# A change to a kernel

A Trainium2 kernel in raw Bass. Each change is traced through the code before it is run; then its result is given, and at the end why.

## The inputs

From the reference program:

~~~python
D_MODEL = 2048
BATCH = 1
SEQ = 256
DEPTH = 1
DEC_BATCH = 8
DEC_SEQ = 1
PAST_LEN = 1024
PAGE_SIZE = 128
N_ATTN_HEADS = 16
HEAD_DIM = 64
ATTN_WIDTH = N_ATTN_HEADS * HEAD_DIM
MOBA_BLOCK = 256
MOBA_TOPK = 3
Q_SWEEP = 16
D_INNER = D_MODEL
SSM_HEADDIM = 64
N_SSM_HEADS = D_INNER // SSM_HEADDIM
N_SSM_GROUPS = 8
D_STATE = 128
CONV_WIDTH = 4
CONV_DIM = D_INNER + 2 * N_SSM_GROUPS * D_STATE
SSD_CHUNK = 128
D_FF = -(-8 * D_MODEL // (3 * 256)) * 256
EPS = 1e-6
IN_PROJ_DIM = 3 * ATTN_WIDTH + D_INNER + CONV_DIM + N_SSM_HEADS + 2 * D_MODEL
kernel_name = "moba_mamba2_gated_parallel_decoder_step"
_drawn_inputs = setup_inputs
def setup_inputs(seed: int = 0) -> dict:
    key = jax.random.key(seed)
    ks = jax.random.split(key, 28)
    f32 = jnp.float32
    n_pages = PAST_LEN // PAGE_SIZE
    n_used = DEC_BATCH * n_pages
    n_phys = n_used + (n_used + 3) // 4
    def nrm(k, shape, scale=1.0):
        return scale * jax.random.normal(k, shape, f32)
    def gain(k, n):
        return 1.0 + 0.05 * jax.random.normal(k, (DEPTH, n), f32)
    page_table = jax.random.permutation(ks[6], n_phys)[:n_used].reshape(DEC_BATCH, n_pages).astype(jnp.int32)
    dt0 = jnp.exp(jax.random.uniform(ks[11], (DEPTH, N_SSM_HEADS), f32, math.log(1e-3), math.log(1e-1)))
    dt_bias = dt0 + jnp.log(-jnp.expm1(-dt0))
    a_log = jnp.log(jax.random.uniform(ks[12], (DEPTH, N_SSM_HEADS), f32, 1.0, 16.0))
    return {
        "x_prompt": nrm(ks[0], (BATCH, SEQ, D_MODEL)),
        "x_sample": nrm(ks[1], (DEC_BATCH, DEC_SEQ, D_MODEL)),
        "cache_k": nrm(ks[2], (DEPTH, n_phys, PAGE_SIZE, N_ATTN_HEADS, HEAD_DIM)),
        "cache_v": nrm(ks[3], (DEPTH, n_phys, PAGE_SIZE, N_ATTN_HEADS, HEAD_DIM)),
        "state_conv": nrm(ks[4], (DEPTH, DEC_BATCH, CONV_WIDTH - 1, CONV_DIM)),
        "state_ssm": nrm(ks[5], (DEPTH, DEC_BATCH, N_SSM_HEADS, SSM_HEADDIM, D_STATE), 0.3),
        "page_table": page_table,
        "norm_mix_pre": gain(ks[7], D_MODEL),
        "w_in": nrm(ks[8], (DEPTH, D_MODEL, IN_PROJ_DIM), D_MODEL ** -0.5),
        "conv_w": nrm(ks[9], (DEPTH, CONV_WIDTH, CONV_DIM), CONV_WIDTH ** -0.5),
        "conv_b": nrm(ks[10], (DEPTH, CONV_DIM), 0.01),
        "dt_bias": dt_bias,
        "a_log": a_log,
        "d_skip": 1.0 + 0.05 * jax.random.normal(ks[13], (DEPTH, N_SSM_HEADS), f32),
        "ssm_norm": gain(ks[14], D_INNER),
        "w_attn_out": nrm(ks[15], (DEPTH, ATTN_WIDTH, D_MODEL), ATTN_WIDTH ** -0.5),
        "w_ssm_out": nrm(ks[16], (DEPTH, D_INNER, D_MODEL), D_INNER ** -0.5),
        "w_out": nrm(ks[17], (DEPTH, D_MODEL, D_MODEL), D_MODEL ** -0.5),
        "norm_mix_post": gain(ks[18], D_MODEL),
        "norm_ffn_pre": gain(ks[19], D_MODEL),
        "w_gate": nrm(ks[20], (DEPTH, D_MODEL, D_FF), D_MODEL ** -0.5),
        "w_up": nrm(ks[21], (DEPTH, D_MODEL, D_FF), D_MODEL ** -0.5),
        "w_down": nrm(ks[22], (DEPTH, D_FF, D_MODEL), D_FF ** -0.5),
        "norm_ffn_post": gain(ks[23], D_MODEL),
    }
def setup_inputs(seed=0):
    import zlib
    import numpy as np
    out = dict(_drawn_inputs(seed))
    spreads = {}
    factors = {'conv_b': 3.569}
    for name, (base, spread) in spreads.items():
        noise = np.random.default_rng([zlib.crc32(name.encode()), seed]).standard_normal(out[name].shape)
        drawn = base * np.exp(spread * noise) if base else spread * noise
        out[name] = __import__('jax').numpy.asarray(drawn.astype(out[name].dtype))
    for name, factor in factors.items():
        out[name] = (out[name] * factor).astype(out[name].dtype)
    return out
~~~

## The kernel

This version passes the check below. Parts that the changes do not touch are left out, as marked.

~~~python
import concourse.bass as bass
from concourse import mybir
from contextlib import ExitStack
fp32 = mybir.dt.float32
f32r = mybir.dt.float32r
i32 = mybir.dt.int32
ALU = mybir.AluOpType
ACT = mybir.ActivationFunctionType
AX = mybir.AxisListType
P = 128
D = 2048
KT = D // P
TP = 256
NB = 8
T = TP + NB
HEADS = 16
HD = 64
AW = HEADS * HD
AT = AW // P
SH = 32
NG = 8
NST = 128
XT = 16
CT = XT + 2 * NG
FF = 5632
FT = FF // P
# ... lines 27 to 34 left out
COL_Q, COL_Z, COL_X, COL_DT, COL_GA, COL_GS = 0, 3072, 5120, 9216, 9248, 11296
# ... lines 36 to 38 left out
def bass_hybrid_decoder_layer(nc, a, o):
    ctx = ExitStack()
    with ctx:
        def sem(name):
            return ctx.enter_context(nc.semaphore(name))
        base = (nc.sbuf_base + 63) // 64 * 64
        room = [base]
# ... lines 46 to 56 left out
        ones = keep("ones", [P, P])
# ... lines 58 to 61 left out
        eps = keep("eps", [P, 1])
        zero = keep("zero", [P, 1])
        gains = keep("gains", [P, 5, KT])
# ... lines 65 to 71 left out
        sq = keep("sq", [P, 2, T])
# ... lines 73 to 75 left out
        def at(name, shape, dt, offset):
            n = 4
            for s in shape[1:]:
                n *= s
            assert arena + offset + n <= room_end, (name, arena + offset + n - room_end)
            return nc.alloc_sbuf_tensor_at(name, shape, dt, offset=arena + offset)
        K = 1024
        M0 = (room_end - arena - 16 * K) // 64 * 64
        attn = at("attn", [P, AT, T], fp32, M0)
        tails = at("tails", [P, CT, 3 + NB], fp32, M0 + AT * T * 4)
        state_t = at("state_t", [P, CT, NB, 3], fp32, M0 + 10 * K)
        cmask = at("cmask", [P, 3 * P], fp32, M0 + 13 * K)
        dt_raw = at("dt_raw", [SH, T], fp32, M0 + 14 * K + 512)
        TILE16 = KT * T * 4
        x_hi = at("x_hi", [P, KT, T], f32r, 0)
        x_lo = at("x_lo", [P, KT, T], f32r, TILE16)
        A0 = 2 * TILE16
# ... lines 93 to 95 left out
        xbc = at("xbc", [P, CT, T], fp32, A0)
        A1 = A0 + 2 * TILE16
# ... lines 98 to 110 left out
        assert 12 * T * 4 + 20 * K <= 2 * TILE16
        dt_w = at("dt_w", [SH, 6, T], fp32, A1)
        S0 = A1 - K
        bcrow = at("bcrow", [NB, 2 * NG * P], fp32, S0 + 40 * K)
        xdt = at("xdt", [P, 2, D], fp32, S0 + 8 * K)
        btok = at("btok", [P, 2, NG * P], fp32, S0 + 24 * K)
# ... lines 117 to 122 left out
        cbm = at("cbm", [P, 2, P], fp32, S0 + 46 * K)
        dtok = at("dtok", [P, 2, 2, SH], fp32, S0 + 47 * K)
        acum = at("acum", [P, 2, SH], fp32, S0 + 47 * K + 512)
        dend = at("dend", [P, 2, SH], fp32, S0 + 47 * K + 768)
        cdec = at("cdec", [P, SH], fp32, S0 + 48 * K)
        hfin = at("hfin", [P, 2, P], fp32, S0 + 48 * K + 128)
        expand = at("expand", [SH, D], fp32, A1 + 7 * K)
        crow = at("crow", [3 + NB, CONVC], fp32, A1)
# ... lines 131 to 136 stand in the diff
        F0 = A1 + TILE16
        kv = at("kv", [P, 4, AW], fp32, F0)
        vm = at("vm", [P, AW], fp32, F0)
        qb = at("qb", [P, 2, AW], fp32, F0 + 16 * K)
# ... lines 141 to 147 stand in the diff
        stx = at("stx", [P, 4, P], fp32, W0 + 4 * K)
        assert W0 + 6 * K <= M0
        own_v = at("own_v", [NB, AW], fp32, M0 + 10 * K)
# ... lines 151 to 156 stand in the diff
        x1 = at("x1", [P, KT, T], fp32, A0 + TILE16)
        xtok2 = at("xtok2", [P, 3, D], fp32, F0 + TILE16)
        g_hi = at("g_hi", [P, FT, T], f32r, A0)
        g_lo = at("g_lo", [P, FT, T], f32r, A0 + FT * T * 4)
        glu = at("glu", [P, 3, 2, T], fp32, A0 + 2 * FT * T * 4)
        fo = at("fo", [P, KT, T], fp32, 0)
        x2 = at("x2", [P, KT, T], fp32, TILE16)
        ytok = at("ytok", [P, 3, D], fp32, A0)
        gemm_ps = [ctx.enter_context(nc.psum_tensor(f"gemm{n}", [P, 512], fp32)) for n in range(4)]
        side = [ctx.enter_context(nc.psum_tensor(f"side{n}", [P, 512], fp32)) for n in range(4)]
        q_row = nc.dram_tensor("q_row", [NB, AW], fp32, kind="Internal").ap()
        bc_row = nc.dram_tensor("bc_row", [NB, 2, NG * P], fp32, kind="Internal").ap()
# ... lines 169 to 185 left out
        ph_qkv = Phase([w_in], COL_Q, KT, 12, x_hi, x_lo)
        ph_dt = Phase([w_in], COL_DT, KT, 1, x_hi, x_lo, per=1)
        ph_xbc = Phase([w_in], COL_X, KT, 16, x_hi, x_lo)
        ph_gs = Phase([w_in], COL_GS, KT, 8, x_hi, x_lo)
        ph_ga = Phase([w_in], COL_GA, KT, 8, x_hi, x_lo)
        ph_z = Phase([w_in], COL_Z, KT, 8, x_hi, x_lo)
        ph_ao = Phase([w_ao], 0, AT, 8, a_hi, a_lo, per=4)
        ph_so = Phase([w_so], 0, KT, 8, x_hi, x_lo)
        ph_o = Phase([w_o], 0, KT, 8, m_hi, m_lo)
        ph_ff = Phase([w_g, w_u], 0, KT, 44, x_hi, x_lo)
        ph_dn = Phase([w_d], 0, FT, 8, g_hi, g_lo)
        loaded = [sem(f"loaded{s}") for s in range(RING)]
        free_out = [sem("free_out0"), sem("free_out1")]
        (hi_done, lo_done, mm_done, consts_in, pages_in, state_in, consts_made, x_in, x_tr, x_cp, nrm_sq, nrm_mm,
         nrm_sd, nrm_rs, h_mul, h_hi, h_lo, tok_tr, tok_out, cst_tr, cst_cp, qk_staged, v_staged, s_mm, s_masked,
# ... lines 201 to 204 left out
         st_new, st_prod, st_sum, ysam_done, z_tanh, u_done, un_sq, un_mm, un_sd, un_rs, un_mul, own_in, own_mul,
         own_sum, own_put, k_mul, k_red, sel_mm, sel_dve, max_tr, max_dve, max_mm, p_sub, p_exp, p_sum, p_mm,
         p_rcp, p_done, v_mm, v_cp, u_hi, u_lo, a_hi_done, a_lo_done, ao_sum, ao_hi, ao_lo, x1_done, x1_out,
         x1_in, ff_tanh, ff_hi, ff_lo, y2_done, y_tr, y_cp, y_out, cs_out, y_cp2, o_scaled, f_scaled, qb_in, pz_done, vm_done) = [sem(n) for n in (
            "hi_done lo_done mm_done consts_in pages_in state_in consts_made x_in x_tr x_cp nrm_sq nrm_mm "
            "nrm_sd nrm_rs h_mul h_hi h_lo tok_tr tok_out cst_tr cst_cp qk_staged v_staged s_mm s_masked "
# ... lines 211 to 214 left out
            "ysam_done z_tanh u_done un_sq un_mm un_sd un_rs un_mul own_in own_mul own_sum own_put k_mul "
            "k_red sel_mm sel_dve max_tr max_dve max_mm p_sub p_exp p_sum p_mm p_rcp p_done v_mm v_cp u_hi "
            "u_lo a_hi_done a_lo_done ao_sum ao_hi ao_lo x1_done x1_out x1_in ff_tanh ff_hi ff_lo y2_done "
# ... lines 218 to 222 left out
        st_out = [sem(f"st_out{s}") for s in range(2)]
        CONSTS = 13 + 5 + NB
        def wait(eng, s, v):
            if not isinstance(v, int) or v > 0:
                eng.wait_ge(s, v)
        def then(eng, ins, s, v):
            ins.then_inc(s, 1)
            eng.wait_ge(s, v)
# ... lines 231 to 236 left out
        def blocks(eng, ph, step, evac=None, before=None, side_work=None):
            n = 2 * ph.loads
            def previous(i, j):
                par = (ph.pair0 + j - 1) % 2
                evac(ph.per * i + j - 1, par, (ph.pair0 + j - 1 - par) // 2 + ph.per // 2 * i)
            def body(i, first):
                for j in range(ph.per):
                    for q in range(n):
                        step(i, j, q, j * n + q)
                        if q == ph.lag - 1 and j == 0:
                            first()
                        elif q == ph.lag - 1 and evac:
                            previous(i, j)
                        if side_work:
                            side_work(i, j * n + q)
            body(0, before or (lambda: None))
            if ph.iters > 1:
                with eng.Fori(1, ph.iters) as i:
                    body(i, (lambda: previous(i, 0)) if evac else (lambda: None))
            end = ph.pairs - 1
            par = (ph.pair0 + end) % 2
            return (lambda: evac(end, par, (ph.pair0 + end - par) // 2)) if evac else None
# ... lines 259 to 264 left out
        def one(t, k):
            return t[:, bass.ds(k, 1)].rearrange("p o t -> p (o t)")
# ... lines 267 to 271 left out
        def earlier(i, m, lag, per):
            i, m = (i - 1, m - lag + per) if m < lag else (i, m - lag)
            return None if isinstance(i, int) and i < 0 else (i, m)
# ... lines 275 to 283 left out
        def _(sp):
# ... lines 285 to 308 left out
            with nc.allow_non_contiguous_dma(reason="per-channel vectors"):
                for n, g in enumerate(("norm_mix_pre", "norm_mix_post", "norm_ffn_pre", "norm_ffn_post", "ssm_norm")):
                    sp.dma_start(gains[:, n, :], vec(a[g][0])).then_inc(consts_in, 16)
# ... lines 312 to 346 left out
            sp.wait_ge(y_done, 2 * NG)
            sp.wait_ge(fin_out, 16 * NG)
# ... lines 349 to 387 left out
            def state_store(i, m):
                dst = state_rows(ho, 2 * i + m // 4, m % 4)
                sp.wait_ge(st_sum, 8 * i + m + 1)
                sp.dma_start(dst, st[:, m % 2]).then_inc(st_out[m % 2], 16)
            def state_load(i, m):
# ... lines 393 to 395 left out
                wait(sp, st_out[m % 2], 16 * (4 * i + m // 2))
# ... lines 397 to 421 left out
            for s in range(2):
                sp.wait_ge(st_out[s], 16 * 2 * NB)
            sp.wait_ge(ct_out, 32)
            sp.wait_ge(ao_lo, KT)
# ... lines 426 to 433 left out
            sp.wait_ge(mm_done, block_no(ph_dn, 0, 0))
# ... lines 435 to 443 left out
        def _(gp):
# ... lines 445 to 475 left out
            for b in range(NB):
                ins = gp.affine_select(out=hmask[:, :], in_=hmask[:, :], compare_op=ALU.not_equal, fill=1.0,
                                       base=-HEADS * b, pattern=[[-1, HEADS]], channel_multiplier=1)
                made_one(ins)
            assert made[0] == CONSTS
            for par in range(2):
                gp.wait_ge(free_out[par], none_free(ph_qkv)[par])
# ... lines 483 to 488 left out
            def stage_v(i):
                wait(gp, pv_mm, 2 * i)
                gp.tensor_copy(v_head[:, :, :], vtok[:, :, bass.ds(P * i, P)]).then_inc(v_staged, 1)
            def conv_pair(i, j):
                base = (ph_xbc.pair0 + j) // 2 * 2 + 2 * i
                for n in range(2):
                    t = 4 * i + 2 * j + n
                    wait(gp, conv_step, 4 * t - 4)
                    gp.tensor_copy(news(conv_in, n)[:, :, 0:3],
                                   state_t[:, bass.ds(t, 1)].rearrange("p o b w -> p (o b) w")).then_inc(conv_st, 1)
                for n in range(2):
                    t = 4 * i + 2 * j + n
                    gp.wait_ge(free_out[(ph_xbc.pair0 + j) % 2], base + n + 1)
# ... lines 502 to 523 left out
            for g in range(NG):
# ... lines 525 to 530 left out
                gp.tensor_tensor(out=by_head(xw[:, :]), in0=by_head(xw1[:, 0]), in1=w, op=ALU.mult).then_inc(xwf_done, 1)
            gp.wait_ge(y_done, 2 * NG)
            gp.wait_ge(fin_mm, NG)
            gp.wait_ge(fin_out, 16 * NG)
# ... lines 535 to 537 left out
            then(gp, gp.affine_select(out=expand[:, :], in_=expand[:, :], compare_op=ALU.is_ge, fill=0.0,
                                      base=HD - 1, pattern=[[-1, D]], channel_multiplier=HD), ex_made, 3)
            def k_times_q(i):
                for n in range(2):
                    b = 2 * i + n
                    gp.wait_ge(qb_in, 16 * b + 16)
                    for g in range(NPG):
                        s = g % 4
                        gp.wait_ge(kv_in[s], 16 * (2 * b + g // 4 + 1))
                        gp.tensor_tensor(out=kv[:, s], in0=kv[:, s], in1=qb[:, n], op=ALU.mult).then_inc(k_mul, 1)
# ... lines 548 to 551 left out
            def place_p(b):
# ... lines 553 to 557 left out
                gp.tensor_copy(pz[:, :, bass.ds(HEADS * b, HEADS)], cols).then_inc(pz_done, 1)
# ... lines 559 to 563 left out
        def _(act):
            def func(out, in_, f=ACT.Copy, **kw):
                return nc.scalar.activation(out, in_, f, **kw)
# ... lines 567 to 579 left out
            def root(n):
                act.wait_ge(nrm_mm, KT * (n + 1))
                wait(act, nrm_rs, n)
                func(stat[:, :], side[3][:, 0:T], ACT.Sqrt, bias=eps[:, 0:1], scale=1.0 / D).then_inc(nrm_sd, 1)
            def x_hi_from(src, n):
                for k in range(KT):
                    act.wait_ge(h_mul, KT * n + k + 1)
                    func(x_hi[:, k, :], src[:, k, :]).then_inc(h_hi, 1)
# ... lines 588 to 595 left out
            def qkv_evac(pr, par, gen):
                for n in range(2):
                    act.wait_ge(mm_done, last_block(ph_qkv, pr, n))
                    func(one(qkv, 2 * pr + n), gemm_ps[2 * par + n][:, 0:T]).then_inc(free_out[par], 1)
# ... lines 600 to 602 left out
            last = blocks(act, ph_qkv, hi_of(ph_qkv), qkv_evac)
            last = blocks(act, ph_dt, hi_of(ph_dt), dt_evac, last)
# ... lines 605 to 622 left out
            def attn_out(i):
                act.wait_ge(pv_mm, 2 * i + 2)
                func(attn[:, bass.ds(i, 1), 0:TP].rearrange("p o t -> p (o t)"), side[3][:, 0:TP]).then_inc(attn_cp, 1)
            def attn_act(i, qq):
                if qq == 1 and not (isinstance(i, int) and i == 0):
                    attn_out(i - 1)
                if qq in (4, 5):
# ... lines 630 to 632 left out
                    for m, cols in enumerate((slice(0, P), slice(P, 3 * P))):
                        ins = func(att_s[:, x, cols], att_s[:, x, cols], ACT.Exp, scale=SCALE,
                                   bias=att_st[:, x, 2 + m:3 + m], accum_out=att_st[:, x, 4 + m:5 + m])
# ... lines 636 to 641 left out
            last = blocks(act, ph_xbc, hi_of(ph_xbc), conv_evac, None, attn_act)
            last()
            attn_out(AT - 1)
            act.wait_ge(free_out[ph_dt.pair0 % 2], none_free(ph_dt)[ph_dt.pair0 % 2])
            then(act, func(dt_w[:, 0, :], dt_raw[:, :], ACT.Abs, bias=heads_c[:, 0:1]), dt_act, 1)
            then(act, func(dt_w[:, 1, :], dt_w[:, 0, :], ACT.Exp, scale=-1.0), dt_act, 2)
            then(act, func(dt_w[:, 2, :], dt_w[:, 1, :], ACT.Ln, bias=1.0), dt_act, 3)
            then(act, func(heads_c[:, 2:3], heads_c[:, 1:2], ACT.Exp), dt_act, 4)
# ... lines 650 to 664 left out
            for s in range(2 * NG):
# ... lines 666 to 678 left out
            fin_copy(NG - 1)
            act.wait_ge(y_mm, 2 * NG)
            act.wait_ge(m_done, 2 * NG)
            act.wait_ge(xw_done, 2 * NG)
# ... lines 683 to 691 left out
            def gate_evac(ph, gate):
                def evac(pr, par, gen):
                    for n in range(2):
                        act.wait_ge(mm_done, last_block(ph, pr, n))
                        func(one(gate, 2 * pr + n), gemm_ps[2 * par + n][:, 0:T], ACT.Tanh, scale=0.5)\
# ... lines 697 to 699 left out
            last = blocks(act, ph_gs, hi_of(ph_gs), gate_evac(ph_gs, gate_s))
            last = blocks(act, ph_ga, hi_of(ph_ga), gate_evac(ph_ga, gate_a), last)
            last()
            act.wait_ge(p_sub, 1)
            func(sc[:, :, :, :], sc[:, :, :, :], ACT.Exp, scale=SCALE).then_inc(p_exp, 1)
            def z_evac(pr, par, gen):
                for n in range(2):
# ... lines 707 to 709 left out
                    func(sq[:, n, :], gemm_ps[2 * par + n][:, 0:T], ACT.Tanh, scale=0.5).then_inc(z_tanh, 1)
            def state_act(i, m):
# ... lines 712 to 714 left out
                for t in range(4):
                    ins = func(stx[:, t, :], bc[:, s, 0, (t // 2) * P:(t // 2 + 1) * P],
                               scale=xdts[:, 4 * r + t, bass.ds(b, 1)])
                ins.then_inc(stx_done, 1)
            act.wait_ge(sx_mul, 1)
            blocks(act, ph_z, hi_of(ph_z), z_evac, None, state_act)()
            act.wait_ge(v_cp, 1)
            act.wait_ge(attn_cp, AT)
            for k in range(AT):
                func(a_hi[:, k, :], attn[:, k, :]).then_inc(a_hi_done, 1)
            act.wait_ge(mm_done, block_no(ph_ao, 0, 0))
# ... lines 726 to 740 stand in the diff
                    act.wait_ge(ao_sum, t + 1)
                    func(one(m_hi, t), one(gate_s, t), scale=0.5).then_inc(ao_hi, 1)
            def copy_evac(ph, dst):
                def evac(pr, par, gen):
                    for n in range(2):
                        act.wait_ge(mm_done, last_block(ph, pr, n))
# ... lines 747 to 753 stand in the diff
            root(1)
            root(2)
            act.wait_ge(mm_done, block_no(ph_ff, 0, 0))
            x_hi_from(mo, 1)
            def ff_evac(pr, par, gen):
                if par == ph_ff.pair0 % 2:
                    for n in range(2):
                        act.wait_ge(mm_done, last_block(ph_ff, pr, n))
                        func(glu[:, 0, n, :], gemm_ps[2 * par + n][:, 0:T], ACT.Tanh, scale=0.5).then_inc(ff_tanh, 1)
                else:
                    for n in range(2):
                        act.wait_ge(free_out[par], 2 * gen + n + 1)
                        func(one(g_hi, pr - 1 + n), glu[:, 2, n, :]).then_inc(ff_hi, 1)
            blocks(act, ph_ff, hi_of(ph_ff), ff_evac)()
            blocks(act, ph_dn, hi_of(ph_dn), copy_evac(ph_dn, fo))()
# ... lines 769 to 773 left out
        def _(dve):
            v = nc.vector
            def mul(out, x, y):
                return v.tensor_tensor(out, x, y, ALU.mult)
            def stt(out, x, scalar, y, op0, op1):
                return v.scalar_tensor_tensor(out=out, in0=x, scalar=scalar, in1=y, op0=op0, op1=op1)
            def lo_of(ph):
                def step(i, j, q, qq):
# ... lines 782 to 784 left out
                    v.tensor_tensor(w_lo[:, w, 0:kts], raw[:, s, 0:kts, n * P:(n + 1) * P],
                                    w_hi[:, w, 0:kts].bitcast(fp32), ALU.subtract).then_inc(lo_done, 1)
                return step
            def squares(src, n, ready=None):
                for k in range(KT):
                    if ready:
                        dve.wait_ge(ready[0], ready[1] + k + 1)
                    wait(dve, nrm_mm, KT * n + k - 1)
                    mul(sq[:, k % 2, :], src[:, k, :], src[:, k, :]).then_inc(nrm_sq, 1)
            def scale_by_norm(dst, src, n, gain, done):
                dve.wait_ge(nrm_sd, n + 1)
                then(dve, v.reciprocal(stat_r[:, :], stat[:, :]), nrm_rs, n + 1)
                for k in range(KT):
                    ins = stt(dst[:, k, :], src[:, k, :], gains[:, gain, k:k + 1], stat_r[:, :], ALU.mult, ALU.mult)
                    ins.then_inc(*done)
            def x_lo_from(src, hi, lo, done, n, count):
                for k in range(count):
                    dve.wait_ge(done[0], n + k + 1)
                    v.tensor_tensor(lo[:, k, :], src[:, k, :], hi[:, k, :].bitcast(fp32), ALU.subtract)\
# ... lines 804 to 807 left out
            x_lo_from(xT, x_hi, x_lo, (h_hi, h_lo), 0, KT)
            blocks(dve, ph_qkv, lo_of(ph_qkv))
            blocks(dve, ph_dt, lo_of(ph_dt))
# ... lines 811 to 813 left out
            def conv_evac(pr, par, gen):
                for n in range(2):
                    t = 2 * pr + n
                    k = [conv_k[:, w, bass.ds(t, 1)] for w in range(4)]
                    dve.wait_ge(free_out[par], 2 * gen + n + 1)
                    then(dve, v.tensor_scalar(conv_out[:, n, :], conv_in[:, n, 0:CW], k[0], conv_bias[:, bass.ds(t, 1)],
                                              ALU.mult, ALU.add), conv_step, 4 * t + 1)
                    for w in range(1, 4):
                        then(dve, stt(conv_out[:, n, 0:CW], conv_in[:, n, w:w + CW], k[w],
                                      conv_out[:, n, 0:CW], ALU.mult, ALU.add), conv_step, 4 * t + 1 + w)
                for n in range(2):
                    t = 2 * pr + n
                    dve.wait_ge(conv_tanh, t + 1)
                    x = one(xbc, t)
                    stt(x[:, 0:TP], conv_th[:, n, 0:TP], 1.0, conv_out[:, n, 0:TP], ALU.add, ALU.mult)
                    new = [z[:, n, TP + 3:TP + 3 + 4 * NB - 3:4] for z in (conv_th, conv_out)]
                    stt(x[:, TP:T], new[0], 1.0, new[1], ALU.add, ALU.mult).then_inc(xbc_done, 1)
            def attn_dve(i, qq):
                if qq in (3, 4):
# ... lines 833 to 835 left out
                    then(dve, v.tensor_tensor(att_s[:, x, :], side[x][:, 0:3 * P], cmask[:, :], ALU.add),
# ... lines 837 to 839 left out
                    then(dve, ins, s_max, 2 * i + x + 1)
                    v.tensor_scalar(att_st[:, x, 2:4], att_st[:, x, 0:2], -SCALE, None, ALU.mult).then_inc(s_nmax, 1)
                if qq in (5, 6):
                    x = qq - 5
                    dve.wait_ge(s_exp, 2 * i + x + 1)
                    then(dve, v.reciprocal(att_st[:, x, 6:8], att_st[:, x, 4:6]), s_rcp, 2 * i + x + 1)
                    for m, cols in enumerate((slice(0, P), slice(P, 3 * P))):
                        ins = v.tensor_scalar(att_s[:, x, cols], att_s[:, x, cols], att_st[:, x, 6 + m:7 + m], None,
                                              ALU.mult)
                    ins.then_inc(s_norm, 1)
            blocks(dve, ph_xbc, lo_of(ph_xbc), conv_evac, None, attn_dve)()
            dve.wait_ge(tail_cp, CT)
            dve.wait_ge(dt_act, 4)
            then(dve, v.tensor_scalar(dt_w[:, 3, :], dt_raw[:, :], heads_c[:, 0:1], 0.0, ALU.add, ALU.max), dt_dve, 1)
            then(dve, v.tensor_tensor(dt_w[:, 4, :], dt_w[:, 3, :], dt_w[:, 2, :], ALU.add), dt_dve, 2)
            then(dve, v.tensor_scalar(dt_w[:, 5, :], dt_w[:, 4, :], heads_c[:, 2:3], -1.0, ALU.mult, ALU.mult),
                 dt_dve, 3)
            dve.wait_ge(dt_tr, 1)
            then(dve, v.tensor_copy(dtok[:, :, :, :].rearrange("p k c h -> p (k c h)"), side[0][:, 0:P]), dt_tok, 1)
            dve.wait_ge(dt_sum, 1)
            then(dve, v.tensor_copy(acum[:, :, :].rearrange("p c h -> p (c h)"), side[1][:, 0:2 * SH]), dt_ac, 1)
            v.tensor_tensor(dend[:, :, :].rearrange("p c h -> p (c h)"), side[1][:, 2 * SH:4 * SH],
                            acum[:, :, :].rearrange("p c h -> p (c h)"), ALU.subtract).then_inc(dt_ac, 1)
            for n in range(12):
                c, m = n // 6, n % 6
                if m < 4:
                    dve.wait_ge(xb_tr, n + 1)
                    w = dtok[:, 0, c, 8 * m:8 * m + 8].unsqueeze(2).to_broadcast([P, 8, HD])
                    v.tensor_tensor(xdt[:, c, m * 512:(m + 1) * 512].rearrange("p (h d) -> p h d", d=HD),
                                    side[n % 4][:, :].rearrange("p (h d) -> p h d", d=HD), w, ALU.mult)\
                        .then_inc(xb_cp[0], 1)
            def ssd_seg(s):
# ... lines 872 to 874 left out
                for h in range(4):
                    ins = v.tensor_scalar(seg[:, c, h * P:(h + 1) * P], side[c][:, h * P:(h + 1) * P],
                                          acum[:, c, 4 * g + h:4 * g + h + 1], 0.0, ALU.subtract, ALU.min)
                ins.then_inc(seg_done, 1)
                dve.wait_ge(cb_mm, s + 1)
                mul(cbm[:, c, :], side[2 + c][:, 0:P], upper[:, :]).then_inc(cbm_done, 1)
            def ssd_y(s):
                g, c = s // 2, s % 2
                dve.wait_ge(y_mm, s + 1)
                for t in range(2):
                    x = xbc[:, 2 * g + t, c * P:(c + 1) * P]
                    ins = stt(x, x, dskip[:, 2 * g + t:2 * g + t + 1], gemm_ps[c][:, t * P:(t + 1) * P],
                              ALU.mult, ALU.add)
                ins.then_inc(y_done, 1)
            ssd_seg(0)
            for s in range(2 * NG):
                g, c = s // 2, s % 2
                if s + 1 < 2 * NG:
# ... lines 893 to 895 left out
                mul(seg[:, c, :].rearrange("p (h i) -> p h i", h=4), dec[:, c, :].rearrange("p (h i) -> p h i", h=4),
                    cbm[:, c, :].unsqueeze(1).to_broadcast([P, 4, P])).then_inc(m_done, 1)
                if c == 1:
                    dve.wait_ge(cx_exp, g + 1)
                    cx = cexp[:, :].rearrange("p (h i) -> p h i", h=4)
                    mul(cx, cx, xbc[:, XT + NG + g, P:2 * P].unsqueeze(1).to_broadcast([P, 4, P])).then_inc(cx_done, 1)
                if s:
                    ssd_y(s - 1)
            ssd_y(2 * NG - 1)
            dve.wait_ge(ex_cp, 1)
            mul(xdts[:, :, :], xbc[:, 0:XT, TP:T], scal[:, :, 0:NB]).then_inc(sx_mul, 1)
            dve.wait_ge(own_in, 48)
            qk = own_qk[:, 0, :]
            then(dve, mul(qk, qk, own_qk[:, 1, :]), own_mul, 1)
            then(dve, v.tensor_reduce(out=m_w[0:NB, 0, 0:HEADS], in_=qk.rearrange("p (h d) -> p h d", d=HD), axis=AX.X,
                                      op=ALU.add), own_sum, 1)
            then(dve, v.tensor_copy(sc[:, NPG], dmask[:, :].unsqueeze(2).to_broadcast([P, NB, HEADS])), own_sum, 2)
# ... lines 913 to 915 left out
            def k_sum(b, g):
                dve.wait_ge(k_mul, NPG * b + g + 1)
                v.tensor_reduce(out=sc[:, g, bass.ds(b, 1), :].rearrange("p o h -> p (o h)"),
# ... lines 919 to 928 left out
            blocks(dve, ph_gs, lo_of(ph_gs), None, None, k_sums(ph_gs))
            blocks(dve, ph_ga, lo_of(ph_ga), None, None, k_sums(ph_ga))
# ... lines 931 to 934 left out
            def sel(ins):
                step[0] += 1
                then(dve, ins, sel_dve, step[0])
# ... lines 938 to 947 left out
            sel(v.tensor_scalar(rest, m_w[:, 3, :], -1.0, 1.0, ALU.mult, ALU.add))
            for n in (2, 1):
                sel(v.tensor_tensor(eq, m_w[:, n, :], low, ALU.is_equal))
                sel(mul(m_w[:, n, :], eq, rest))
                sel(v.tensor_tensor(rest, rest, m_w[:, n, :], ALU.subtract))
            for n in range(NBLK):
                drop = (rest if n == 0 else m_w[:, n, :]).unsqueeze(1).to_broadcast([P, 2, P])
                sel(stt(scp[:, 2 * n:2 * n + 2], drop, NEG, scp[:, 2 * n:2 * n + 2], ALU.mult, ALU.add))
# ... lines 956 to 958 left out
            then(dve, v.tensor_reduce(out=m_w[:, 6, 0:1], in_=side[2][:, 0:P], axis=AX.X, op=ALU.max), max_dve, 2)
            v.tensor_scalar(m_w[:, 7, :], ident[:, :], m_w[:, 6, 0:1], None, ALU.mult).then_inc(max_dve, 1)
            dve.wait_ge(max_mm, 1)
            every = [P, NPG + 1, P]
            v.tensor_tensor(scp, scp, side[3][:, 0:P].unsqueeze(1).to_broadcast(every), ALU.subtract).then_inc(p_sub, 1)
# ... lines 964 to 967 left out
            then(dve, v.reciprocal(m_w[:, 9, :], side[0][:, 0:P]), p_rcp, 1)
            mul(scp, scp, m_w[:, 9, :].unsqueeze(1).to_broadcast(every)).then_inc(p_done, 1)
            def z_evac(pr, par, gen):
                for n in range(2):
                    t = 2 * pr + n
                    dve.wait_ge(z_tanh, t + 1)
                    then(dve, stt(tmp[:, n, :], sq[:, n, :], 1.0, gemm_ps[2 * par + n][:, 0:T], ALU.add, ALU.mult),
                         free_out[par], 2 * gen + n + 1)
                    x = one(xbc, t)
                    v.tensor_copy(one(zs, t), tmp[:, n, TP:T])
                    stt(x[:, 0:TP], tmp[:, n, 0:TP], 0.5, x[:, 0:TP], ALU.mult, ALU.mult).then_inc(u_done, 1)
            def state_step(i, m):
                b, r, s, n = 2 * i + m // 4, m % 4, m % 2, 8 * i + m
                dve.wait_ge(stx_done, n + 1)
                for t in range(4):
                    ins = stt(st[:, s, t, :], st[:, s, t, :], scal[:, 4 * r + t, bass.ds(NB + b, 1)], stx[:, t, :],
                              ALU.mult, ALU.add)
                then(dve, ins, st_new, n + 1)
                cb = bc[:, s, 1, :].rearrange("p (g n) -> p g n", g=2).unsqueeze(2).to_broadcast([P, 2, 2, P])
                then(dve, mul(stx[:, :, :].rearrange("p (g t) n -> p g t n", g=2),
                              st[:, s].rearrange("p (g t) n -> p g t n", g=2), cb), st_prod, n + 1)
                v.tensor_reduce(out=ysam[:, 4 * r:4 * r + 4, bass.ds(b, 1)].rearrange("p t o -> p (t o)"),
                                in_=stx[:, :, :], axis=AX.X, op=ALU.add).then_inc(st_sum, 1)
            blocks(dve, ph_z, lo_of(ph_z), z_evac, None, state_step)()
            dve.wait_ge(v_mm, NB * NPG + 1)
            for n in range(2):
                own = hmask[:, 8 * n:8 * n + 8].unsqueeze(2).to_broadcast([P, 8, HD])
                v.tensor_tensor(vm[:, n * 512:(n + 1) * 512].rearrange("p (h d) -> p h d", d=HD),
                                side[n][:, :].rearrange("p (h d) -> p h d", d=HD), own, ALU.mult).then_inc(vm_done, 1)
            dve.wait_ge(u_done, KT)
            dve.wait_ge(st_sum, 4 * NB)
            xn = xbc[:, 0:XT, TP:T]
            then(dve, mul(xn, xn, dskip[:, :].unsqueeze(2).to_broadcast([P, XT, NB])), ysam_done, 1)
            then(dve, v.tensor_tensor(xn, xn, ysam[:, :, :], ALU.add), ysam_done, 2)
            then(dve, mul(xn, xn, zs[:, :, :]), ysam_done, 3)
            then(dve, v.tensor_scalar(xn, xn, 0.5, None, ALU.mult), ysam_done, 4)
# ... lines 1004 to 1031 stand in the diff
                    dve.wait_ge(mm_done, last_block(ph_ao, pr, n))
                    stt(t, t, 1.0, gemm_ps[2 * par + n][:, 0:T], ALU.add, ALU.mult).then_inc(free_out[par], 1)
            def so_evac(pr, par, gen):
                for n in range(2):
                    t = 2 * pr + n
                    ga, gs = one(gate_a, t), one(gate_s, t)
                    dve.wait_ge(mm_done, last_block(ph_so, pr, n))
                    then(dve, stt(gs, gs, 1.0, gemm_ps[2 * par + n][:, 0:T], ALU.add, ALU.mult),
                         free_out[par], 2 * gen + n + 1)
                    v.tensor_tensor(gs, gs, ga, ALU.add).then_inc(ao_sum, 1)
                for n in range(2):
                    t = 2 * pr + n
                    dve.wait_ge(ao_hi, t + 1)
# ... lines 1045 to 1052 stand in the diff
                dve.wait_ge(free_out[par], none_free(ph_o)[par])
            squares(mo, 1)
            scale_by_norm(mo, mo, 1, 1, (o_scaled, 1))
            for k in range(KT):
                dve.wait_ge(x_cp, KT + k + 1)
                dve.wait_ge(o_scaled, k + 1)
                v.tensor_tensor(x1[:, k, :], x1[:, k, :], mo[:, k, :], ALU.add).then_inc(x1_done, 1)
            squares(x1, 2, (x1_done, 0))
            scale_by_norm(mo, x1, 2, 2, (h_mul, 1))
            x_lo_from(mo, x_hi, x_lo, (h_hi, h_lo), KT, KT)
            def ff_evac(pr, par, gen):
                other = 1 - par
                if par == ph_ff.pair0 % 2:
                    for n in range(2):
                        dve.wait_ge(ff_tanh, pr + n + 1)
                        stt(glu[:, 1, n, :], glu[:, 0, n, :], 1.0, gemm_ps[2 * par + n][:, 0:T], ALU.add, ALU.mult)\
                            .then_inc(free_out[par], 1)
                else:
                    for n in range(2):
                        dve.wait_ge(mm_done, last_block(ph_ff, pr, n))
                        dve.wait_ge(free_out[other], 2 * (gen - ph_ff.pair0 % 2) + n + 1)
                        stt(glu[:, 2, n, :], glu[:, 1, n, :], 0.5, gemm_ps[2 * par + n][:, 0:T], ALU.mult, ALU.mult)\
                            .then_inc(free_out[par], 1)
                    for n in range(2):
                        t = pr - 1 + n
                        dve.wait_ge(ff_hi, t + 1)
                        v.tensor_tensor(one(g_lo, t), glu[:, 2, n, :], one(g_hi, t).bitcast(fp32), ALU.subtract)\
                            .then_inc(ff_lo, 1)
            dve.wait_ge(x1_out, 16)
            blocks(dve, ph_ff, lo_of(ph_ff), ff_evac)()
            blocks(dve, ph_dn, lo_of(ph_dn))
            for par in range(2):
                dve.wait_ge(free_out[par], none_free(ph_dn)[par])
# ... lines 1086 to 1089 left out
                dve.wait_ge(f_scaled, k + 1)
                v.tensor_tensor(x2[:, k, :], x2[:, k, :], fo[:, k, :], ALU.add).then_inc(y2_done, 1)
            for n in range(1, 12, 2):
                dve.wait_ge(y_tr, n + 1)
                v.tensor_copy(*y_dst(n)).then_inc(y_cp2, 1)
        @block.tensor
        def _(pe):
            mm = nc.tensor.matmul
# ... lines 1098 to 1104 stand in the diff
                    if q == 0:
                        wait(pe, free_out[par], 2 * ((ph.pair0 + j) // 2 + ph.per // 2 * i))
                    pe.wait_ge(lo_done, block_no(ph, i, qq) + 1)
                    w = (2 * ph.load0 + qq) % RING
# ... lines 1109 to 1114 stand in the diff
                    ins.then_inc(mm_done, 1)
                return step
            def x_turns(src, n0):
                for k in range(KT):
                    if n0:
                        wait(pe, x_cp, n0 + k - 3)
                    else:
                        wait(pe, x_cp, k - 3)
# ... lines 1123 to 1126 left out
            def norm_sums(n, out):
                for k in range(KT):
                    pe.wait_ge(nrm_sq, KT * n + k + 1)
                    mm(out[:, 0:T], ones[:, :], sq[:, k % 2, :], start=(k == 0), stop=(k == KT - 1)).then_inc(nrm_mm, 1)
            pe.wait_ge(consts_made, 3)
            pe.wait_ge(x_in, 48)
            x_turns(xtok, 0)
            pe.wait_ge(x_cp, KT)
            norm_sums(0, side[3])
            pe.wait_ge(state_in, 16)
            pe.wait_ge(nrm_sd, 1)
            for n in range(8):
                wait(pe, cst_cp, n - 3)
                for u in range(4):
# ... lines 1141 to 1148 stand in the diff
                pe.wait_ge(free_out[par], none_free(ph_dt)[par])
            for n in range(14):
                wait(pe, tok_cp[n % 2], (n - 4) // 2 + 1)
                if n < 8:
                    for u in range(4):
                        src = qkv[:, AT * (1 + n // 4) + 4 * (n % 2) + u, (n // 2) % 2 * P:((n // 2) % 2 + 1) * P]
                        ins = turn(side[n % 4][:, u * P:(u + 1) * P], src)
                else:
# ... lines 1157 to 1161 left out
            def attn_pe(i, qq):
                if qq in (0, 1):
# ... lines 1164 to 1168 left out
                    mm(side[x][:, 0:P], q[:, 0:P], k[:, 0:P], start=True, stop=True)
                    mm(side[x][:, P:3 * P], q[:, P:TP], k[:, 0:TP], start=True, stop=True).then_inc(s_mm, 1)
# ... lines 1171 to 1177 left out
                if qq == 7:
                    pe.wait_ge(v_staged, i + 1)
                    wait(pe, attn_cp, i)
                    for x in range(2):
                        pe.wait_ge(pt_cp, 2 * i + x + 1)
                        rows = slice(x * HD, (x + 1) * HD)
                        mm(side[3][rows, 0:TP], v_head[:, 0, rows], att_pt[:, x, 0:TP], start=True, stop=False)
                        mm(side[3][rows, P:TP], v_head[:, 1, rows], att_pt[:, x, TP:3 * P], start=False, stop=True)\
                            .then_inc(pv_mm, 1)
            def xbc_step(ph):
                step = mm_of(ph)
# ... lines 1189 to 1193 left out
            blocks(pe, ph_xbc, xbc_step(ph_xbc))
            pe.wait_ge(dt_dve, 3)
            pe.wait_ge(attn_cp, AT)
# ... lines 1197 to 1203 left out
            for w, m in enumerate((upper, ones)):
                for c in range(2):
                    ins = mm(side[1][:, (2 * w + c) * SH:(2 * w + c + 1) * SH], m[:, :], dtok[:, 1, c, :],
# ... lines 1207 to 1214 left out
            for n in range(12):
                c, m = n // 6, n % 6
                copied(n - 4)
                for u in range(4):
                    ins = turn(side[n % 4][:, u * P:(u + 1) * P], xbc[:, 4 * m + u, c * P:(c + 1) * P])
# ... lines 1220 to 1222 left out
            def ssd_rc(s):
# ... lines 1224 to 1227 left out
                for h in range(4):
                    ins = mm(side[c][:, h * P:(h + 1) * P], dtok[:, 1, c, 4 * g + h:4 * g + h + 1].to_broadcast([P, P]),
# ... lines 1230 to 1232 left out
                mm(side[2 + c][:, 0:P], xbc[:, XT + g, c * P:(c + 1) * P], xbc[:, XT + NG + g, c * P:(c + 1) * P],
                   start=True, stop=True).then_inc(cb_mm, 1)
            ssd_rc(0)
            for s in range(2 * NG):
                g, c = s // 2, s % 2
                if s + 1 < 2 * NG:
                    ssd_rc(s + 1)
                if c == 0:
                    pe.wait_ge(xw_done, 2 * g + 1)
                    wait(pe, ht_cp, g)
                    mm(gemm_ps[2][:, 0:256], btok[:, 0, g * P:(g + 1) * P], xw1[:, 0, :], start=True, stop=True)\
# ... lines 1244 to 1249 left out
                for h in range(4):
                    out = gemm_ps[c][(h % 2) * HD:(h % 2 + 1) * HD, (h // 2) * P:(h // 2 + 1) * P]
                    ins = mm(out, xdt[:, c, (4 * g + h) * HD:(4 * g + h + 1) * HD], seg[:, c, h * P:(h + 1) * P],
                             start=True, stop=(c == 0))
                    if c:
                        ins = mm(out, hT0[:, h * HD:(h + 1) * HD], cexp[:, h * P:(h + 1) * P], start=False, stop=True)
                ins.then_inc(y_mm, 1)
                if c:
# ... lines 1258 to 1260 left out
                    for t in range(2):
                        out, cols = gemm_ps[3][:, t * P:(t + 1) * P], slice(t * P, (t + 1) * P)
                        mm(out, xw[:, cols], btok[:, 0, g * P:(g + 1) * P], start=True, stop=False)
                        ins = mm(out, xw1[:, 1, cols], btok[:, 1, g * P:(g + 1) * P], start=False, stop=True)
                    ins.then_inc(fin_mm, 1)
            pe.wait_ge(seg_done, 2 * NG)
            pe.wait_ge(cx_exp, NG)
            pe.wait_ge(cbm_done, 2 * NG)
            for n in range(4):
                for u in range(4):
                    ins = turn(side[n][0:NB, u * P:(u + 1) * P], xbc[:, XT + 4 * n + u, TP:T])
# ... lines 1272 to 1275 left out
            for t in range(XT):
                ins = mm(side[0][:, t * 2 * NB:(t + 1) * 2 * NB], expand[:, t * P:(t + 1) * P], dt_w[:, 3, 0:2 * NB],
# ... lines 1278 to 1286 left out
            pe.wait_ge(y_done, 2 * NG)
            pe.wait_ge(fin_cp, NG)
            blocks(pe, ph_gs, mm_of(ph_gs))
            blocks(pe, ph_ga, mm_of(ph_ga))
            pe.wait_ge(ct_cp, 8)
            pe.wait_ge(k_red, NB * NPG)
            for n in range(2):
                ins = mm(side[n][:, :], ones[:, :], sc[:, 4 * n:4 * n + 4].rearrange("p g b h -> p (g b h)"),
# ... lines 1295 to 1299 left out
            mm(side[3][:, 0:P], ones[:, :], m_w[:, 7, :], start=True, stop=True).then_inc(max_mm, 1)
            pe.wait_ge(p_sum, 1)
            mm(side[0][:, 0:P], ones[:, :], m_w[:, 8, :], start=True, stop=True).then_inc(p_mm, 1)
            pe.wait_ge(p_done, 1)
            def v_page(i, m):
# ... lines 1305 to 1308 left out
                for n in range(2):
                    ins = mm(side[n][:, :], pz[:, g, :], kv[:, g % 4, n * 512:(n + 1) * 512],
                             start=(isinstance(i, int) and i == 0 and m == 0), stop=False)
# ... lines 1312 to 1316 left out
            pe.wait_ge(p_done, 1)
            blocks(pe, ph_z, mm_of(ph_z), None, None, z_side)
            for n in range(2):
                ins = mm(side[n][:, :], sc[0:NB, NPG].rearrange("p b h -> p (b h)"), own_v[:, n * 512:(n + 1) * 512],
                         start=False, stop=True)
            ins.then_inc(v_mm, 1)
            pe.wait_ge(vm_done, 2)
# ... lines 1324 to 1342 stand in the diff
            pe.wait_ge(x_cp, 2 * KT)
# ... lines 1344 to 1353 stand in the diff
            pe.wait_ge(nrm_sd, 4)
            for n in range(12):
                m = n // 3
                wait(pe, (y_cp, y_cp2)[n % 2], (n - 4) // 2 + 1)
                c = n % 3
                for u in range(4):
                    out = side[n % 4][0:(P if c < 2 else NB), u * P:(u + 1) * P]
# ... lines 1361 to 1386 left out
~~~

## The check

Each version is built for the chip and then run in the instruction-level simulator with its race detector on. The run must end, and the outputs must be finite and agree with the reference within bounds. A version can fail by a data race, a semaphore race, a deadlock, NaN or inf, wrong values, a read of memory that it has not written, or a refusal by the build. The simulator fills memory that was never written with NaN and refuses most reads of bytes that still belong to an earlier tile.

## Change 1, to the kernel above

~~~diff
--- before.py
+++ after.py
@@ -131,6 +131,7 @@
         scal = at("scal", [P, XT, 2 * NB], fp32, M0 + 14 * K)
         xdts = at("xdts", [P, XT, NB], fp32, M0 + 15 * K)
         ysam = at("ysam", [P, XT, NB], fp32, M0 + 15 * K + 512)
+        un = at("un", [P, 4, T], fp32, M0 + 10 * K)
         zs = at("zs", [P, XT, NB], fp32, M0 + AT * T * 4)
         gate_s = at("gate_s", [P, KT, T], fp32, A0 + TILE16)
         gate_a = at("gate_a", [P, KT, T], fp32, A1)
@@ -141,7 +142,6 @@
         pz = at("pz", [P, NPG, P], fp32, F0 + 16 * K)
         bc = at("bc", [P, 2, 2, 256], fp32, F0 + 20 * K)
         sc = at("sc", [P, NPG + 1, NB, HEADS], fp32, F0 + 24 * K)
-        un = at("un", [P, 2, T], fp32, F0 + 24 * K)
         W0 = F0 + 24 * K + (NPG + 1) * P * 4
         m_w = at("m_w", [P, 10, P], fp32, W0)
         st = at("st", [P, 2, 4, P], fp32, W0)
@@ -151,6 +151,7 @@
         own_qk = at("own_qk", [NB, 2, AW], fp32, F0 + 8 * K)
         a_hi = at("a_hi", [P, AT, T], f32r, F0)
         a_lo = at("a_lo", [P, AT, T], f32r, F0 + AT * T * 4)
+        u_sq = at("u_sq", [P, KT, T], fp32, F0 + TILE16)
         m_hi = at("m_hi", [P, KT, T], f32r, A0)
         m_lo = at("m_lo", [P, KT, T], f32r, F0)
         mo = at("mo", [P, KT, T], fp32, A1)
@@ -726,15 +727,17 @@
             def u_hi_of(g):
                 for n in range(2):
                     act.wait_ge(un_mul, 2 * g + n + 1)
-                    func(one(x_hi, 2 * g + n), one(xbc, 2 * g + n)).then_inc(u_hi, 1)
+                    func(x_hi[:, 2 * g + n, :], xbc[:, 2 * g + n, :]).then_inc(u_hi, 1)
             def norm_act(i, qq):
-                if qq % 2:
-                    g = 4 * i + qq // 2
-                    if not (isinstance(i, int) and g == 0):
-                        u_hi_of(g - 1)
-                    act.wait_ge(un_mm, 2 * g + 2)
-                    wait(act, un_rs, g)
-                    func(un[:, 0, :], side[3][:, 0:T], ACT.Sqrt, bias=eps[:, 0:1], scale=1.0 / 256).then_inc(un_sd, 1)
+                B = (0 if isinstance(i, int) else 8) + qq
+                if 0 <= B - 4 < NG:
+                    g = B - 4
+                    act.wait_ge(un_mm, g + 1)
+                    wait(act, un_mul, 2 * g - 6)
+                    func(un[:, g % 4, :], side[g % 4][:, 0:T], ACT.Sqrt, bias=eps[:, 0:1], scale=1.0 / 256)\
+                        .then_inc(un_sd, 1)
+                if 0 <= B - 7 < NG:
+                    u_hi_of(B - 7)
             def so_evac(pr, par, gen):
                 for n in range(2):
                     t = 2 * pr + n
@@ -747,7 +750,6 @@
                         func(one(dst, 2 * pr + n), gemm_ps[2 * par + n][:, 0:T]).then_inc(free_out[par], 1)
                 return evac
             blocks(act, ph_ao, hi_of(ph_ao), None, None, norm_act)
-            u_hi_of(NG - 1)
             blocks(act, ph_so, hi_of(ph_so), so_evac)()
             blocks(act, ph_o, hi_of(ph_o), copy_evac(ph_o, mo))()
             x_copies(x1, KT)
@@ -1004,28 +1006,27 @@
             dve.wait_ge(v_mm, NB * NPG + 2)
             v.tensor_copy(attn[:, :, TP:T], side[2][:, 0:AT * NB].rearrange("p (k b) -> p k b", b=NB)).then_inc(v_cp, 1)
             x_lo_from(attn, a_hi, a_lo, (a_hi_done, a_lo_done), 0, AT)
+            for s in range(2):
+                dve.wait_ge(st_out[s], 16 * 2 * NB)
+            for t in range(KT):
+                mul(u_sq[:, t, :], xbc[:, t, :], xbc[:, t, :]).then_inc(un_sq, 1)
             def u_lo_of(g):
                 for n in range(2):
                     t = 2 * g + n
                     dve.wait_ge(u_hi, t + 1)
-                    v.tensor_tensor(one(x_lo, t), one(xbc, t), one(x_hi, t).bitcast(fp32), ALU.subtract)\
+                    v.tensor_tensor(x_lo[:, t, :], xbc[:, t, :], x_hi[:, t, :].bitcast(fp32), ALU.subtract)\
                         .then_inc(u_lo, 1)
             def norm_dve(i, qq):
-                g = 4 * i + qq // 2
-                if qq % 2 == 0:
-                    wait(dve, un_mm, 2 * g)
-                    for n in range(2):
-                        x = one(xbc, 2 * g + n)
-                        mul(sq[:, n, :], x, x).then_inc(un_sq, 1)
-                    if not (isinstance(i, int) and g < 2):
-                        u_lo_of(g - 2)
-                else:
+                B = (0 if isinstance(i, int) else 8) + qq
+                if 0 <= B - 5 < NG:
+                    g = B - 5
                     dve.wait_ge(un_sd, g + 1)
-                    then(dve, v.reciprocal(un[:, 1, :], un[:, 0, :]), un_rs, g + 1)
-                    for n in range(2):
-                        t = 2 * g + n
-                        stt(one(xbc, t), one(xbc, t), gains[:, 4, bass.ds(t, 1)], un[:, 1, :], ALU.mult, ALU.mult)\
+                    then(dve, v.reciprocal(un[:, g % 4, :], un[:, g % 4, :]), un_rs, g + 1)
+                    for t in (2 * g, 2 * g + 1):
+                        stt(xbc[:, t, :], xbc[:, t, :], gains[:, 4, t:t + 1], un[:, g % 4, :], ALU.mult, ALU.mult)\
                             .then_inc(un_mul, 1)
+                if 0 <= B - 8 < NG:
+                    u_lo_of(B - 8)
             def ao_evac(pr, par, gen):
                 for n in range(2):
                     t = one(gate_a, 2 * pr + n)
@@ -1045,8 +1046,7 @@
                     stt(one(m_lo, t), one(gate_s, t), 0.5, one(m_hi, t).bitcast(fp32), ALU.mult, ALU.subtract)\
                         .then_inc(ao_lo, 1)
             last = blocks(dve, ph_ao, lo_of(ph_ao), ao_evac, None, norm_dve)
-            for g in (NG - 2, NG - 1):
-                u_lo_of(g)
+            u_lo_of(NG - 1)
             blocks(dve, ph_so, lo_of(ph_so), so_evac, last)()
             blocks(dve, ph_o, lo_of(ph_o))
             for par in range(2):
@@ -1098,7 +1098,7 @@
             def turn(out, in_):
                 k = in_.shape[0]
                 return mm(out, in_, ident[0:k, 0:k], start=True, stop=True)
-            def mm_of(ph):
+            def mm_of(ph, ready=None, base=0):
                 def step(i, j, q, qq):
                     n, kg, kts = q % 2, q // 2, k_tiles(ph, q)
                     par = (ph.pair0 + j) % 2
@@ -1109,6 +1109,8 @@
                     out = gemm_ps[2 * par + n][:, 0:T]
                     for k in range(kts):
                         x = kg * KG + k
+                        if ready and n == 0 and j == 0 and isinstance(i, int):
+                            pe.wait_ge(ready, base + x + 1)
                         mm(out, w_hi[:, w, k], ph.hi[:, x], start=(x == 0), stop=False)
                         mm(out, w_hi[:, w, k], ph.lo[:, x], start=False, stop=False)
                         ins = mm(out, w_lo[:, w, k], ph.hi[:, x], start=False, stop=(x == ph.kt - 1))
@@ -1141,8 +1143,7 @@
                     t = 4 * n + u
                     ins = turn(side[n % 4][:, u * 24:(u + 1) * 24], ctok[:, t * P:(t + 1) * P])
                 ins.then_inc(cst_tr, 1)
-            pe.wait_ge(h_lo, KT)
-            blocks(pe, ph_qkv, mm_of(ph_qkv))
+            blocks(pe, ph_qkv, mm_of(ph_qkv, h_lo))
             blocks(pe, ph_dt, mm_of(ph_dt))
             pe.wait_ge(cst_cp, 8)
             for par in range(2):
@@ -1324,19 +1325,17 @@
             for k in range(AT):
                 ins = mm(side[2][:, k * NB:(k + 1) * NB], vm[:, k * P:(k + 1) * P], bsel[:, :], start=True, stop=True)
             ins.then_inc(v_mm, 1)
-            pe.wait_ge(a_lo_done, AT)
             def norm_pe(i, qq):
-                if qq % 2:
-                    g = 4 * i + qq // 2
-                    wait(pe, un_sd, g)
+                if isinstance(i, int) and i == 0:
+                    g = qq
+                    wait(pe, un_sd, g - 3)
                     for n in range(2):
                         pe.wait_ge(un_sq, 2 * g + n + 1)
-                        mm(side[3][:, 0:T], ones[:, :], sq[:, n, :], start=(n == 0), stop=(n == 1)).then_inc(un_mm, 1)
-            blocks(pe, ph_ao, mm_of(ph_ao), None, None, norm_pe)
-            pe.wait_ge(u_lo, KT)
-            blocks(pe, ph_so, mm_of(ph_so))
-            pe.wait_ge(ao_lo, KT)
-            blocks(pe, ph_o, mm_of(ph_o))
+                        ins = mm(side[g % 4][:, 0:T], ones[:, :], u_sq[:, 2 * g + n, :], start=(n == 0), stop=(n == 1))
+                    ins.then_inc(un_mm, 1)
+            blocks(pe, ph_ao, mm_of(ph_ao, a_lo_done), None, None, norm_pe)
+            blocks(pe, ph_so, mm_of(ph_so, u_lo))
+            blocks(pe, ph_o, mm_of(ph_o, ao_lo))
             pe.wait_ge(x_in, 96)
             pe.wait_ge(v_cp, 1)
             x_turns(xtok2, KT)
@@ -1344,10 +1343,8 @@
             norm_sums(1, side[3])
             pe.wait_ge(nrm_sd, 2)
             norm_sums(2, side[3])
-            pe.wait_ge(h_lo, 2 * KT)
-            blocks(pe, ph_ff, mm_of(ph_ff))
-            pe.wait_ge(ff_lo, FT)
-            blocks(pe, ph_dn, mm_of(ph_dn))
+            blocks(pe, ph_ff, mm_of(ph_ff, h_lo, KT))
+            blocks(pe, ph_dn, mm_of(ph_dn, ff_lo))
             pe.wait_ge(nrm_sd, 3)
             norm_sums(3, side[3])
             pe.wait_ge(y2_done, KT)
~~~

### Trace

1. The hunks, in order.
- `un` becomes `[P, 4, T]` at `M0 + 10 * K`. It was `[P, 2, T]` at `F0 + 24 * K`.
- `u_sq` `[P, KT, T]` is new at `F0 + TILE16`.
- ACT: `norm_act` is scheduled by B. It reads `side[g % 4]`, writes `un[:, g % 4]`, and uses `un_mm`, `un_mul`, `un_sd`, `u_hi`. The trailing `u_hi_of(NG - 1)` goes.
- DVE: waits on `st_out`, 16 squares into `u_sq`, an in-place reciprocal, and `u_lo_of` at B - 8. One trailing `u_lo_of(NG - 1)` stays.
- PE: `mm_of` gains `ready`. The whole-tensor waits before qkv, ao, so, o, ff and dn go. `norm_pe` runs only in the first trip, over four side banks, with one `un_mm` per group.

2. Range of B. `ph_ao` has 8 pairs and per=4, so two trips. The removed `g = 4 * i + qq // 2` covered groups 0 to 7, so qq is 0 to 7 and B is 0 to 15. PE does g = 0..7 at qq 0..7. ACT takes square roots at B = 4..11 and `u_hi_of` at B = 7..14, all 8 groups, so its removed tail is not needed. DVE scales at B = 5..12 and does `u_lo_of` at B = 8..15, also all 8. The kept `u_lo_of(NG - 1)` therefore runs group 7 a second time, and `u_lo` ends at 18.

3. Does the second write of `x_lo[:, 14]` and `[:, 15]` race with PE? PE's `ready` wait for x=14 is `u_lo` >= 15, which the first write meets, so that wait alone does not cover the repeat. But every so block begins with `pe.wait_ge(lo_done, block_no(ph, i, qq) + 1)`. The so increments of `lo_done` come from DVE instructions placed after the repeat, in `blocks(dve, ph_so, ...)`. The Trainium skill's TensorE page calls DVE strict FIFO, so the repeat is over before block 0 of so reads anything. The repeat stores the same values: `xbc` 14 and 15 are overwritten only through `m_hi`, after `ao_sum`, which DVE raises later still. No printed wait on `u_lo` exceeds 16. The two DVE writes of one tile follow each other on one FIFO queue. It is wasted work; the residual doubt is whether the race detector demands a wait between them.

4. Bytes of `un`: 4·264·4 = 4224, from M0+10240 to M0+14464. `scal` starts at M0+14336, so the last 128 bytes of `un[:, 3]` lie on `scal[:, 0:2]`. Is `scal` still live? Its printed readers are `sx_mul` and `state_step`, both DVE, both before the squares. ACT writes `un[:, 3]` after `un_mm` >= 4, which needs `un_sq` >= 8, raised after those reads. `own_v` is read by PE before these matmuls. `state_t` and `cmask` were consumed in the conv and attention phase. `zs` ends at M0+8960, below `un`. `xdts` starts at 15 K, above it.

5. Bytes of `u_sq`: TILE16 = 16896, so F0+16896 to F0+33792. `a_lo` ends at 2·8448 = 16896, exactly at its start. Beneath lie, among others, `pz`, `bc`, `sc`, `m_w`, `st` and part of `stx` (33280 on).
- `st`: the store DMAs read it. There are 32 stores, 16 per slot, so 256 per semaphore, and the new `dve.wait_ge(st_out[s], 16 * 2 * NB)` asks for 256, the full count.
- `sc` and `pz`: last read by PE before `v_mm` reaches NB·NPG+1, which DVE waited on.
- `bc`: ACT's reads end before `stx_done`, DVE's in `state_step`. `stx` and `m_w` are DVE's own by then.
- `xtok2` shares the start. Its load is in lines left out, though SP prints `wait_ge(ao_lo, KT)` after the `st_out` waits. `ao_lo` follows every `un_mul`, hence every `un_mm`, so a load behind that line is safe.

6. Are the inputs of the squares complete? `u_done` KT covers columns 0:TP, and `ysam_done` 4 covers TP:T with its own wait. The later in-place scaling of `xbc` follows through `un_sq`, `un_mm`, `un_sd`. All 264 columns of `u_sq` are written before PE reads them under `un_sq` >= 2g+n+1.

7. PSUM. PE at g=0 and 1 overwrites `side[0]` and `side[1]`, read by DVE for `vm`; `pe.wait_ge(vm_done, 2)` stands before. At g=2, `side[2]` was read by the `v_cp` copy. PE has no printed wait on `v_cp` there, but `un_sq` is raised by DVE instructions behind that copy. `side[3]` was last read for `p_sub`, earlier on DVE. Reuse: g=4 waits `un_sd` >= 1, ACT's read of bank 0; g=7 waits 4. Each group opens with `start` in its own bank. Later `x_turns` writes all four banks after so and o, which cannot finish before `u_lo` 16, and so not before every square root.

8. Slots of `un`. ACT at g=4 waits `un_mul` >= 2, both scalings of group 0; at g=7 it waits 8, group 3. The reciprocal in place is held by `then(..., un_rs, g + 1)` before the scalings use it. ACT reading PSUM and writing SBUF is legal, as is the `[P, 1]` gain.

9. Deadlock? At qq=4 PE waits `un_sd` 1; ACT gives it at B=4, needing `un_mm` 1 from PE's qq=0. DVE B=5 needs `un_sd` 1. ACT B=7 gives the square root for g=3 first, so PE's qq=7 (`un_sd` 4) is free, then waits `un_mul` 2 from DVE B=5. DVE B=8 needs `u_hi` 2 from ACT B=7. ACT B=11 (g=7) needs `un_mul` 8 from DVE B=8. DVE B=15 needs `u_hi` 16 from ACT B=14, which needs `un_mul` 16 from DVE B=12. `ao_evac` at DVE step near 2j needs PE block 2j-1, behind `un_sd` 2j-5, given at ACT B=2j-2, which wants only DVE work of B up to 2j-4. Every edge points backward.

10. `ready`. The waits stand at j=0, n=0 of trip 0. Each k group's n=0 block precedes its n=1 block, so every x is awaited once before use; dn reaches x=43 with `ff_lo` >= 44. For ff, base KT gives `h_lo` 17..32. Each lo increment follows its hi wait: `h_hi`, `a_hi_done`, `u_hi`, `ao_hi`, `ff_hi`. Producers on DVE come before that phase's `lo_of` work or, for so to o and ff to dn, in the trailing `()`, so no producer waits on the consumer.

11. `x_hi` is rewritten from ACT B=7, after `act.wait_ge(mm_done, block_no(ph_ao, 0, 0))`, when z has stopped reading it. The `sq` reuse in `squares(mo, 1)` follows DVE's last z read.

12. Weighing. The one oddity is the repeated `u_lo_of(NG - 1)`, ordered before PE's reads by `lo_done`. The riskiest new access is `u_sq` over `st`, closed by the `st_out` waits. The hidden `xtok2` load remains a small doubt. The forecast is a pass; if it fails, a data race on `x_lo` or `u_sq` is likeliest.

Verdict before the run: it passes the check (chance of passing: 83 in 100).

### Result

The version failed with a data race.

~~~text
RaceCondition: Single-core race (core 0)
READ(un_114) without proper synchronization with prior op WRITE(un_114) which is DVE instruction #1122, but this READ is only synchronized with DVE instructions through #1117.
Prior Instruction I-7082 : DVE Reciprocal wait:S[un_sd]>=1 out=[dt.float32@un_114_set:[[1056, 128], [1, 264]]] in=[dt.float32@un_114_set:[[1056, 128], [1, 264]]]  update:S[un_rs]++1
Current Instruction I-7084 : DVE TensorScalarPtr wait:S[un_rs]>=1 out=[dt.float32@xbc_80_set:[[8448, 128], [1, 264]]] in=[dt.float32@xbc_80_set:[[8448, 128], [1, 264]], dt.float32@gains_60_set+64:[[80, 128], [1, 1]], dt.float32@un_114_set:[[1056, 128], [1, 264]]] op0=AluOpType.mult reverse0=False op1=AluOpType.mult reverse1=False apply_transpose=False is_tensor_scalar_addr=False is_scalar_tensor_tensor=True is_tensor_tensor_scan=False negate_second_output=False  update:S[un_mul]++1
~~~

## Trying a fix

I-7082, the group 0 reciprocal, writes un[:, 0]; the scaling I-7084 reads it behind `un_rs` >= 1, yet is ordered only through DVE #1117, short of #1122. In trip 0 that increment would order it. So the pair is likely group 0 issued again in trip 1, after B = 5..7 had brought `un_rs` to 3. `(0 if isinstance(i, int) else 8)` does this if the one-trip `Fori(1, 2)` yields the Python integer 1, which is inferred: B restarts at 0 and every count is stale. The repair must choose by trip number, whichever type `i` has, in `norm_dve` and `norm_act` alike. The `ready` test has the same slip, with only redundant waits. The trailing `u_lo_of(NG - 1)` repeats a group that B = 15 handles.

~~~diff
--- before.py
+++ after.py
@@ -730,5 +730,5 @@
                     func(x_hi[:, 2 * g + n, :], xbc[:, 2 * g + n, :]).then_inc(u_hi, 1)
             def norm_act(i, qq):
-                B = (0 if isinstance(i, int) else 8) + qq
+                B = (0 if isinstance(i, int) and i == 0 else 8) + qq
                 if 0 <= B - 4 < NG:
                     g = B - 4
@@ -1018,5 +1018,5 @@
                         .then_inc(u_lo, 1)
             def norm_dve(i, qq):
-                B = (0 if isinstance(i, int) else 8) + qq
+                B = (0 if isinstance(i, int) and i == 0 else 8) + qq
                 if 0 <= B - 5 < NG:
                     g = B - 5
@@ -1047,5 +1047,4 @@
                         .then_inc(ao_lo, 1)
             last = blocks(dve, ph_ao, lo_of(ph_ao), ao_evac, None, norm_dve)
-            u_lo_of(NG - 1)
             blocks(dve, ph_so, lo_of(ph_so), so_evac, last)()
             blocks(dve, ph_o, lo_of(ph_o))
@@ -1110,5 +1109,5 @@
                     for k in range(kts):
                         x = kg * KG + k
-                        if ready and n == 0 and j == 0 and isinstance(i, int):
+                        if ready and n == 0 and j == 0 and isinstance(i, int) and i == 0:
                             pe.wait_ge(ready, base + x + 1)
                         mm(out, w_hi[:, w, k], ph.hi[:, x], start=(x == 0), stop=False)
~~~

B now runs 0 to 15 whether the second trip gives an integer or a register, so each reciprocal waits for its own count and groups 3 to 7 are scaled once. `un_sd` and `un_rs` end at 8, `un_mul`, `u_hi` and `u_lo` at 16. No space changes. The second half of the schedule runs for the first time, so an overlap under `u_sq` or `un`, or the left-out `xtok2` load, may still show a hidden race; a pass is likelier. Chance of passing: 82 in 100.

The patched version passed the check.

The pass bears out the inferred integer: with a non-integer `i` the two B edits would change nothing. It cures the fault and gives up no overlap. The `ready` edit and the removed tail were not tested alone. The cause's "repeats a group that B = 15 handles" is false for the failing version, which never reached B = 15; there the tail was group 7's only `u_lo_of`. The patched version was not run on a chip.

## Why change 1 failed

A wait orders a reader behind a producer only if its count is still unmet when that producer issues. The replaced `g = 4 * i + qq // 2` gave each group its own target whether `i` was an integer or not.

A chip may be harmed too. The Trainium skill's VectorE page says DRAIN does not make a same-engine read-after-write safe. Later (not run), `u_hi` stops at 4, from `u_hi_of(0)` twice, while the tail waits for 15: a hang.

The trace in hindsight. Step 2 failed: "so qq is 0 to 7 and B is 0 to 15" took the `else 8` branch for granted. The type of `i` in the one-trip `Fori` was never questioned. The printed code gave cause: `attn_act` writes `not (isinstance(i, int) and i == 0)`, and the diff's own `norm_pe` writes `isinstance(i, int) and i == 0`. Those tests compare the value too.

Step 8 then closed the reciprocal by `then(..., un_rs, g + 1)`, which holds only for a first visit. Its ACT waits at g=4 and g=7 are not in the failing build, where ACT stops at g=3. Step 9's backward edges at B = 8 to 15 do not exist there, so its finding of no deadlock was false too. Step 5's link from `un_mul` to every `un_mm`, and step 7's "every square root", lean on the same schedule: in the failing build ACT's g stops at 3, and groups 3 to 7 get no scaling. Step 3's repeat was not a repeat: the trailing call was the only `u_lo_of` reached, so step 2's `u_lo` ending at 18 was wrong. In the patched version the call would be a repeat, and it is removed. Step 10's "trip 0" is also wrong for `ph_ao`: its waits stand in both trips of the failing version, the second time already met.

To carry over. When a change picks loop work by `isinstance(i, int)`, trace the loop with the index as an integer other than 0 as well. Then check that every `then` target is still unmet when its own increment is issued.
